# A change to a kernel

A Trainium2 kernel in Tile. Each change is traced through the code before it is run; then its result is given, and at the end why.

## The inputs

From the reference program:

~~~python
D_MODEL = 2048
BATCH = 1
SEQ = 256
DEPTH = 2
N_A_LAYERS = DEPTH // 2
N_B_LAYERS = DEPTH - N_A_LAYERS
RW_HEAD = 64
RW_HEADS = D_MODEL // RW_HEAD
RW_DECAY_LORA = max(32, int(round(1.8 * D_MODEL ** 0.5 / 32)) * 32)
RW_A_LORA = max(32, int(round(1.8 * D_MODEL ** 0.5 / 32)) * 32)
RW_GATE_LORA = max(32, int(round(0.6 * D_MODEL ** 0.8 / 32)) * 32)
RW_GN_EPS = RW_HEAD * 1e-5
MLA_HEAD_V = 128
MLA_HEADS = D_MODEL // MLA_HEAD_V
MLA_NOPE = 128
MLA_ROPE = 64
MLA_Q_LORA = D_MODEL // 4
MLA_KV_LORA = 512
ROPE_THETA = 10000.0
BLOCK_Q = 128
FFN_HIDDEN = 4 * D_MODEL
NORM_EPS = 1e-6
N_MOD = 6
kernel_name = "yoco_rwkv7_mla_sandwich_adaln"
~~~

The reference program's inputs, by name, type and shape:

~~~text
x: float32 [1, 256, 2048]
c: float32 [1, 2048]
positions: int32 [1, 256]
ada_w: float32 [2, 2048, 12288]
ada_b: float32 [2, 12288]
norm_g: float32 [2, 4, 2048]
mlp_up: float32 [2, 2048, 8192]
mlp_down: float32 [2, 8192, 2048]
rw_mu: float32 [1, 6, 2048]
rw_rkv: float32 [1, 3, 2048, 2048]
rw_w0: float32 [1, 2048]
rw_w1: float32 [1, 2048, 96]
rw_w2: float32 [1, 96, 2048]
rw_a0: float32 [1, 2048]
rw_a1: float32 [1, 2048, 96]
rw_a2: float32 [1, 96, 2048]
rw_g1: float32 [1, 2048, 256]
rw_g2: float32 [1, 256, 2048]
rw_kk: float32 [1, 2048]
rw_ka: float32 [1, 2048]
rw_rk: float32 [1, 32, 64]
rw_lnx: float32 [1, 2, 2048]
rw_o: float32 [1, 2048, 2048]
mla_dq: float32 [1, 2048, 512]
mla_qnorm: float32 [1, 512]
mla_uq: float32 [1, 512, 16, 192]
mla_o: float32 [1, 2048, 2048]
kv_in_g: float32 [2048]
kv_down: float32 [2048, 576]
kv_norm: float32 [512]
kv_uk: float32 [512, 16, 128]
kv_uv: float32 [512, 16, 128]
~~~

## The kernel

This version passes the check below. Parts that the changes do not touch are left out, as marked.

~~~python
import math
from itertools import chain
from contextlib import ExitStack, nullcontext
import numpy as np
import concourse.bass as bass
import concourse.tile as tile
from concourse import mybir
from concourse._compat import with_exitstack
from concourse.masks import make_identity
F32 = mybir.dt.float32
F32R = mybir.dt.float32r
I32 = mybir.dt.int32
# ... lines 13 to 16 left out
P = 128
D = 2048
KT = D // P
T = 256
# ... lines 21 to 27 left out
EPS = 1e-6
# ... lines 29 to 34 left out
RATE_M = 0.68
# ... lines 36 to 38 left out
KO = 12
LONG = 3
WB = 2
WB_MLP = 4
WB_MLA = 4
MORE_MLP = 3
MORE_MLA = 0
EARLY = 3
# ... lines 47 to 50 left out
COLS = {}
def _cols():
    at = 0
# ... lines 54 to 62 left out
def trunk_kernel(ctx: ExitStack, tc: tile.TileContext, a, out, dbg=None):
    nc = tc.nc
    PE, DVE, ACT, POOL, SP = nc.tensor, nc.vector, nc.scalar, nc.gpsimd, nc.sync
    def pool(stack, name, bufs, **kw):
        return stack.enter_context(tc.tile_pool(name=name, bufs=bufs, reuse_waits="tile", **kw))
    cp = pool(ctx, "cp", 1)
    wp = pool(ctx, "wp", 3)
    sp = pool(ctx, "sp", 2)
    banks = {}
    split = {}
# ... lines 73 to 75 left out
    def psum(stack, **n):
        banks.clear()
        for k, b in n.items():
            banks[k] = pool(stack, f"ps_{k}", b, space=PSUM)
    def pbank(name="pjt"):
        return banks["pj"].tile([P, 512], F32, tag="pj", name=name)
    def rbank(name="rwt"):
        return banks["rw"].tile([P, 512], F32, tag="rw", name=name)
    ident = cp.tile([P, P], F32, name="ident")
# ... lines 85 to 89 left out
    def col(name, i):
        c0 = COLS[name] + i
        return pcol[:, c0 : c0 + 1]
    def cols(name, i, n):
        c0 = COLS[name] + i
        return pcol[:, c0 : c0 + n]
# ... lines 96 to 106 left out
    def rsqrt(x, n, tag, scale=1.0):
# ... lines 108 to 125 left out
    def hilo(hi, lo, x, eng=DVE):
        ACT.copy(hi, x)
        return eng.tensor_sub(lo, x, hi.bitcast(F32))
    room_for = [None]
    def load(src, n=2048, ahead=False):
        raw = room_for[0]() if room_for[0] else None
        if raw is not None:
            SP.dma_start(raw[:, :n], src)
            return raw
        more = split.get("more")
        if more and not ahead:
            split["turn"] += 1
        raw = (more if more and not ahead and split["turn"] > EARLY else wp).tile([P, 2048], F32, tag="raw", name="raw")
        SP.dma_start(raw[:, :n], src)
        return raw
    ada_it = [iter(())]
    rate = [0.0]
    due = [0.0]
    def pump(n):
        due[0] += n
        while due[0] >= 1:
# ... lines 147 to 153 stand in the diff
            m = min(part, n - c0)
            if room:
                hi, lo = room()
# ... lines 157 to 163 stand in the diff
    def mm3(ps, lh, ll, rh, rl, start, stop):
        PE.matmul(ps, lh, rh, start=start, stop=False)
        PE.matmul(ps, lh, rl, start=False, stop=False)
        PE.matmul(ps, ll, rh, start=False, stop=stop)
    def mm3w(ps, wh, wl, xh, xl, start, stop):
        PE.matmul(ps, wh, xh, start=start, stop=False)
        PE.matmul(ps, wh, xl, start=False, stop=False)
        PE.matmul(ps, wl, xh, start=False, stop=stop)
    def up_unit(src, xh, xl, ps):
        for half, (hi, lo) in enumerate(unit(src)):
            for j in range(8):
                kt = half * 8 + j
                s = slice(j * P, (j + 1) * P)
                mm3w(ps, hi[:, s], lo[:, s], xh[:, kt, :], xl[:, kt, :], kt == 0, kt == KT - 1)
    def down_units(srcs, xh, xl, pss, kts, stop=True):
        n = len(kts)
        at = 0
        for src in srcs:
            for hi, lo in unit(src):
                for j in range(2):
                    kt = kts[at]
                    s = slice(j * 512, (j + 1) * 512)
                    for t in range(2):
                        q = slice(t * P, (t + 1) * P)
                        mm3(pss[t], xh[:, kt, q], xl[:, kt, q], hi[:, s], lo[:, s], at == 0, stop and at == n - 1)
                    at += 1
    def part_products(ps, t, kt, part, xh, xl, start, stop):
        q = slice(t * P, (t + 1) * P)
# ... lines 192 to 203 stand in the diff
    DVE.tensor_scalar(ce, ce, 1.0, None, ALU.add)
    DVE.reciprocal(ce, ce)
    DVE.tensor_mul(cact, cols("c", 0, KT), ce)
    sel = cp.tile([P, 1], F32, name="sel")
    SP.dma_start(sel, a["sel"])
    mods = {}
    for l in range(2):
        for m in range(6):
            mods[l, m] = cp.tile([P, KT], F32, name=f"mod{l}{m}")
    def mod_cols(l, m, cb, acc):
        ps = banks["ad"].tile([P, 512], F32, tag="ad", name="modc")
        for j in range(4):
            PE.matmul(ps[:, j : j + 1], acc[:, j * P : (j + 1) * P], sel, start=True, stop=True)
        kt = cb * 4
        DVE.tensor_add(mods[l, m][:, kt : kt + 4], ps[:, 0:4], cols("ada_b", (l * 6 + m) * KT + kt, 4))
    def ada_pe(l, m, cb, c32, pool):
        ps = banks["ad"].tile([P, 512], F32, tag="ad", name="adap")
        for g in range(4):
            raw = load(a["ada"][m, cb, g], ahead=True)
# ... lines 223 to 231 left out
    hold = [None]
    half_done = [False]
    done = set()
    def ada_steps(crow):
        for at, (l, m) in enumerate(ADA_LATER):
            part = sp.tile([P, KT, 2], F32, tag="adpart", name="adpart")
            for kt in range(KT):
                raw = load(a["adat"][at, kt], ahead=True)
# ... lines 240 to 251 left out
    def settle():
        rate[0] = 0.0
        if half_done[0]:
            next(ada_it[0])
    def need(*lm):
        while not done.issuperset(lm):
            next(ada_it[0])
    def gate_rows(l, m, g):
        gc = sp.tile([P, KT], F32, tag="gc", name="gc")
        DVE.tensor_mul(gc, mods[l, m], cols("norm_g", (l * 4 + g) * KT, KT))
        for n in range(4):
            ps = rbank("grow")
            for j in range(4):
                kt = n * 4 + j
                PE.matmul(ps[:, j * P : (j + 1) * P], gc[:, kt : kt + 1].broadcast_to([P, P]), ident,
                          start=True, stop=True)
            yield n, ps
# ... lines 269 to 273 left out
    def big(name):
        return ap_.tile([P, 2, D], F32, tag="big", name=name)
    def sums(tag, n, width, eps=EPS):
        ss = sp.tile([P, 2, n + 1], F32, tag=tag, name=tag)
        POOL.memset(ss[:, :, n : n + 1], width * eps)
        return ss
    def rstd(ss, t, width, tag):
        v = sp.tile([P, 1], F32, tag=tag + "v", name="rrv")
        DVE.tensor_reduce(v, ss[:, t, :], AX.X, ALU.add)
        return rsqrt(v, 1, tag, math.sqrt(width))
    x_in = a["x"].rearrange("(t p) d -> p t d", p=P)
    junk_p = [None]
# ... lines 286 to 291 stand in the diff
        splits(s0, WB)
        p1 = pool(s0, "p1", 1)
        XS = []
        xs0 = p1.tile([P, 4, 4, T], F32R, tag="xs0", name="xs")
        def xs_at(w, z, kt):
            return XS[kt // 4][:, 2 * w + z, kt % 4, :]
        with ExitStack() as s1:
            p2 = pool(s1, "p2", 1)
            p3 = pool(s1, "p3", 1)
            s1b = s1.enter_context(ExitStack())
            p6 = pool(s1b, "p6", 3)
            junk_p[0] = p3
            V = big("V")
            spots, spot_at = [], [0]
            def spot():
                b_ = max(len(XS), 1)
                at = spot_at[0] % (3 + 2 * (4 - b_))
# ... lines 309 to 313 left out
                    t_ = p1.tile([P, 2, 2048], F32, tag=f"xs{b_}", name="early")
# ... lines 315 to 330 left out
            ss = sums("ssx", 2, D)
            for t in range(2):
                for n in range(2):
                    square_sum(x[:, t, n * 1024 : (n + 1) * 1024], ss[:, t, n : n + 1])
                rs = rstd(ss, t, D, "rn")
                DVE.tensor_scalar(x[:, t, :], x[:, t, :], rs, None, ALU.mult)
            A = cp.tile([P, KT], F32, name="A0")
# ... lines 338 to 358 left out
            for cb in range(4):
                for z, n in (("lwa", 8 * DL), ("lg1", 1024)):
                    raw = load(a[z][cb], n)
                    lw_un[z] = [p3.tile([P, n], F32R, tag=z + "hl"[e], name=z, bufs=1) for e in range(2)]
                    hilo(*lw_un[z], raw[:, :n])
                at = iter(())
                if cb < 3:
                    at = chain(ada_pe(0, 1, cb + 1, c32, p3), ada_pe(0, 0, cb + 1, c32, p3))
                ks = slice(cb * 4, cb * 4 + 4)
                xsv[cb] = [p3.tile([P, 4, T], F32R, tag=f"xsv{z}", name="xsv", bufs=XV) for z in range(2)]
                XS.append(p1.tile([P, 4, 4, T], F32R, tag=f"xs{cb}", name="xs") if cb else xs0)
                spots.clear()
                spot_at[0] = 0
                DVE.scalar_tensor_tensor(A[:, ks], mods[0, 1][:, ks], 1.0, cols("norm_g", cb * 4, 4), ALU.add, ALU.mult)
# ... lines 373 to 382 left out
                        xs = p6.tile([P, T], F32, tag="xs", name="xs")
# ... lines 384 to 434 left out
        with ExitStack() as s2:
# ... lines 436 to 461 left out
                        hi = split["hi"].tile([P, 1024], F32R, tag="whi", name="whi")
                        lo = split["lo"].tile([P, 1024], F32R, tag="wlo", name="wlo")
# ... lines 464 to 474 left out
            def rwkv_tile(i):
# ... lines 476 to 678 left out
                py = banks["py"].tile([P, 512], F32, tag="py", name="py")
# ... lines 680 to 733 left out
                rstd = rsqrt(var, 4, "gn")
# ... lines 735 to 765 left out
            flying, nxt, steps = [], 0, 0
            fill, owed, pace = iter(()), 0.0, 16 / STAGGER
            while nxt < KT or flying:
                if nxt < KT and len(flying) < LONG and steps >= STAGGER * nxt:
# ... lines 770 to 775 left out
                    else:
                        o_h = p1.tile([P, KT, T], F32R, tag="xs0", name="oh")
                        o_l = p1.tile([P, KT, T], F32R, tag="xs1", name="ol")
                        yo = p1.tile([P, KT, T], F32R, tag="xs2", name="yo").bitcast(F32).rearrange(
# ... lines 780 to 783 left out
                for g_ in list(flying):
                    if next(g_, 0) == 0:
                        flying.remove(g_)
                owed += pace if flying else 48
                while owed >= 1:
                    owed -= 1
                    next(fill, 0)
            for _ in fill:
                pass
            for i in range(KO, KT):
                split_o(i)
# ... lines 795 to 896 stand in the diff
            elif bi is None:
                ACT.activation(h, ps[:, :T], AF.Copy, scale=s)
# ... lines 899 to 921 stand in the diff
                u = m2.tile([P, T], F32, tag="u", name="u")
                ACT.activation(u, ps[:, :T], AF.Relu)
# ... lines 924 to 987 stand in the diff
                if last:
                    need((l, 5))
                    G = m2.tile([P, D], F32, tag="uh", name="G")
# ... lines 991 to 1004 stand in the diff
                            r.block(t, n, pss[t], True)
                            continue
                        y = ya[:, t, n * 512 : (n + 1) * 512]
                        if g == 0:
# ... lines 1009 to 1021 stand in the diff
                if g < 7:
# ... lines 1023 to 1030 stand in the diff
        posf = cp.tile([P, 2], F32, name="posf")
        DVE.tensor_copy(posf, posi)
        freq = cp.tile([P, 32], F32, name="freq")
        SP.dma_start(freq, a["freq"])
        ang = cp.tile([P, 2, 2, 32], F32, name="ang")
        for t in range(2):
            DVE.tensor_scalar(ang[:, 1, t, :], freq, posf[:, t : t + 1], None, ALU.mult)
# ... lines 1038 to 1042 left out
        nt = cp.tile([P, 2, 2, 32], F32, name="nt")
        for w, off in ((0, 0.25), (1, 0.0)):
            DVE.tensor_scalar(nt[:, w, :, :], ang[:, 1, :, :], 1.0 / (2 * math.pi), off, ALU.mult, ALU.add)
        DVE.tensor_scalar(nt, nt, MAGIC, None, ALU.add)
        DVE.tensor_scalar(nt, nt, MAGIC, None, ALU.subtract)
        DVE.tensor_copy(ang[:, 0, :, :], ang[:, 1, :, :])
        for cst in (C1, C2, C3):
            DVE.scalar_tensor_tensor(ang, nt, -cst, ang, ALU.mult, ALU.add)
        DVE.tensor_scalar(ang[:, 0, :, :], ang[:, 0, :, :], math.pi / 2, None, ALU.add)
        PI = float(np.nextafter(np.float32(math.pi), np.float32(0)))
# ... lines 1053 to 1075 stand in the diff
            si = cs[:, 1, t, :].unsqueeze(1).broadcast_to([P, H, 32])
            tab = q2.tile([P, 2, 8, 32], F32, tag="rope", name="rope")
            ta, tb = tab[:, 0, :H, :], tab[:, 1, :H, :]
            s1, s2 = src[:, :, 0:32], src[:, :, 32:64]
# ... lines 1080 to 1082 left out
            DVE.tensor_mul(ta, s2, co)
            DVE.tensor_mul(tb, s1, si)
            DVE.tensor_add(dst[:, :, 32:64], ta, tb)
# ... lines 1086 to 1093 stand in the diff
                for t in range(2):
                    square_sum(pss[t], ss[:, t, 0:1])
                for t in range(2):
                    DVE.tensor_scalar(cn[:, t, :], pss[t], rstd(ss, t, C_LORA, "rn"), None, ALU.mult)
                for j in range(4):
# ... lines 1099 to 1105 stand in the diff
                for half, (hi, lo) in enumerate(unit(src)):
                    for j in range(2):
                        kt = k * 4 + half * 2 + j
                        s = slice(j * 512, (j + 1) * 512)
# ... lines 1110 to 1167 stand in the diff
            for t in range(2):
                PE.transpose(pt_[:, t * 64 : t * 64 + 64], kc_[:, t * P : (t + 1) * P], ident[:64, :64])
            latent(pc, "qnorm", cqT)
            kr = q2.tile([P, 2, P], F32, tag="kr", name="kr")
            for t in range(2):
                rope(kr[:, t, :64].unsqueeze(1), pt_[:, t * 64 : t * 64 + 64].unsqueeze(1), t, 1)
                DVE.tensor_copy(kr[:, t, 64:], kr[:, t, :64])
            ps = rbank("trk")
            for t in range(2):
# ... lines 1177 to 1190 stand in the diff
                rope(qr[:, t, :].rearrange("p (h d) -> p h d", h=8), pss[t].rearrange("p (h d) -> p h d", h=8), t, 8)
            for j in range(4):
                ps = rbank("trq")
                for t in range(2):
                    PE.transpose(ps[:, t * P : (t + 1) * P], qr[:, t, j * P : (j + 1) * P], ident)
                ACT.copy(qrT[:, n * 4 + j, :], ps[:, :T])
# ... lines 1197 to 1202 left out
        SP.dma_start(dmask, a["dmask"])
        def head(h, ku, qu):
            j = h % 4
            pkq = pbank("pkq")
            for w, (un, ct) in enumerate(((ku, ckT), (qu, cqT))):
                hi, lo = un[j // 2]
                for kt in range(4):
                    s = slice((j % 2) * 512 + kt * P, (j % 2) * 512 + (kt + 1) * P)
                    mm3w(pkq[:, w * T : (w + 1) * T], hi[:, s], lo[:, s], ct[0][:, kt, :], ct[1][:, kt, :], kt == 0, kt == 3)
# ... lines 1212 to 1218 stand in the diff
                nk = (t + 1) * P
                PE.matmul(o, kq[:, q], kq[:, :nk], start=True, stop=False)
                PE.matmul(o, qrT[rp, h // 2, t * P : (t + 1) * P], krT[rp, :nk], start=False, stop=True)
            dg = psc.rearrange("p (b k) -> p b k", b=2)[:, :, 0:P]
            DVE.tensor_tensor(dg, dg, dmask.unsqueeze(1).broadcast_to([P, 2, P]), ALU.add)
            mx = qs.tile([P, 2], F32, tag="mx", name="mx", bufs=2)
            DVE.tensor_reduce(mx[:, 0:1], psc[:, 0:P], AX.X, ALU.max)
            DVE.tensor_reduce(mx[:, 1:2], psc[:, P : 3 * P], AX.X, ALU.max)
            DVE.tensor_scalar(mx, mx, -SCALE, None, ALU.mult)
            pr = q2.tile([P, 3 * P], F32, tag=("cn", "rope")[h % 2], name="pr")
            sm = qs.tile([P, 2], F32, tag="sm", name="sm", bufs=2)
            for t in range(2):
                o = slice(t * P, t * P + (t + 1) * P)
                ACT.activation(pr[:, o], psc[:, o], AF.Exp, scale=SCALE, bias=mx[:, t : t + 1], accum_out=sm[:, t : t + 1])
            DVE.reciprocal(sm, sm)
            for t in range(2):
                o = slice(t * P, t * P + (t + 1) * P)
                DVE.tensor_scalar(pr[:, o], pr[:, o], sm[:, t : t + 1], None, ALU.mult)
            ppt = rbank("ppt")
            for b in range(3):
# ... lines 1239 to 1245 stand in the diff
        rate[0] = RATE_H
        for hg in range(4):
            ku = unit(a["uk"][hg])
            for half in range(2):
                if half == 0:
                    qu = unit(a["uqn"][hg])
                for h in (hg * 4 + half * 2, hg * 4 + half * 2 + 1):
                    head(h, ku, qu)
        if dbg:
# ... lines 1255 to 1264 stand in the diff
def _down(w):
    K, N = w.shape
    return np.ascontiguousarray(w.reshape(K // 512, 4, P, N // 512, 512).transpose(3, 0, 2, 1, 4)).reshape(N // 512, K // 512, P, 2048)
def _consts():
# ... lines 1269 to 1271 left out
    parts = [
# ... lines 1273 to 1279 left out
    return np.concatenate(parts, axis=1).astype(np.float32)
def layouts(x, c, positions, ada_w, ada_b, norm_g, mlp_up, mlp_down,
# ... lines 1282 to 1322 left out
    def heads(w):
# ... lines 1324 to 1345 left out
~~~

## The check

Each version is built for the chip and then run in the instruction-level simulator with its race detector on. The run must end, and the outputs must be finite and agree with the reference within bounds. A version can fail by a data race, a semaphore race, a deadlock, NaN or inf, wrong values, a read of memory that it has not written, or a refusal by the build. The simulator fills memory that was never written with NaN and refuses most reads of bytes that still belong to an earlier tile. Tile gives a tile its slot at its first write; tiles of one tag take their slots in the order in which the code first writes them, while other ready work may be reordered; a deadlock over slots is found when the kernel is built.

## Change 1, to the kernel above

~~~diff
--- before.py
+++ after.py
@@ -147,7 +147,7 @@
             due[0] -= 1
             if next(ada_it[0], 0) == 0:
                 return
-    def unit(src, n=2048, part=1024, room=None):
+    def unit(src, n=2048, part=1024, room=None, eng=(DVE,)):
         raw = load(src, n)
         parts = []
         for c0 in range(0, n, part):
@@ -157,7 +157,7 @@
             else:
                 hi = split["hi"].tile([P, 1024], F32R, tag="whi", name="whi")
                 lo = split["lo"].tile([P, 1024], F32R, tag="wlo", name="wlo")
-            hilo(hi[:, :m], lo[:, :m], raw[:, c0 : c0 + m])
+            hilo(hi[:, :m], lo[:, :m], raw[:, c0 : c0 + m], eng[len(parts) % len(eng)])
             parts.append((hi, lo))
             pump(rate[0])
         return parts
@@ -192,12 +192,12 @@
         hi, lo, at = part
         s = slice(at * 512, at * 512 + 512)
         mm3(ps, xh[:, kt, q], xl[:, kt, q], hi[:, s], lo[:, s], start, stop)
-    def down_halves(srcs, xh, xl, pss, kts, first):
-        parts = [p_ for src in srcs for p_ in unit(src)]
+    def down_halves(blocks, xh, xl, kts):
         with tc.manual_schedule(engines={mybir.EngineType.PE}):
             for t in range(2):
-                for at, kt in enumerate(kts):
-                    part_products(pss[t], t, kt, (*parts[at // 2], at % 2), xh, xl, first and at == 0, at == len(kts) - 1)
+                for parts, pss, first in blocks:
+                    for at, kt in enumerate(kts):
+                        part_products(pss[t], t, kt, (*parts[at // 2], at % 2), xh, xl, first and at == 0, at == len(kts) - 1)
     cact = cp.tile([P, KT], F32, name="cact")
     ce = cp.tile([P, KT], F32, name="ce")
     ACT.activation(ce, cols("c", 0, KT), AF.Exp, scale=-1.0)
@@ -286,6 +286,139 @@
     def square_sum(x, dst):
         j = junk_p[0].tile([P, 1024], mybir.dt.bfloat16, tag="junk", name="junk", bufs=1)
         ACT.activation(j[:, : x.shape[-1]], x, AF.Square, accum_out=dst)
+    class Residual:
+        def __init__(self, x, G, yG):
+            self.x, self.G, self.yG = x, G, yG
+            self.ss = sums("ss", 4, D)
+            self.xs = sums("ssx", 2, D)
+        def block(self, t, n, ps, more):
+            s = slice(n * 512, (n + 1) * 512)
+            y = ps
+            if more:
+                y = self.yG[:, t, s]
+                DVE.tensor_add(y, ps, y)
+            square_sum(y, self.ss[:, t, n : n + 1])
+            DVE.tensor_mul(self.yG[:, t, s], y, self.G[:, s])
+        def update(self, t, then=None):
+            rs = rstd(self.ss, t, D, "rn")
+            w = 512 if then else 1024
+            for n in range(D // w):
+                s = slice(n * w, (n + 1) * w)
+                DVE.scalar_tensor_tensor(self.x[:, t, s], self.yG[:, t, s], rs, self.x[:, t, s], ALU.mult, ALU.add)
+                if then:
+                    then(t, s)
+                else:
+                    square_sum(self.x[:, t, s], self.xs[:, t, n : n + 1])
+        def last(self, blocks, more, nxt, early):
+            heads = []
+            with tc.manual_schedule(engines={mybir.EngineType.PE}):
+                for t in range(2):
+                    for n, pss in blocks:
+                        self.block(t, n, pss[t], more)
+                    self.update(t)
+                    rx = rstd(self.xs, t, D, f"rx{t}")
+                    if early and t == 0:
+                        nxt.early((DVE, POOL))
+                    for h_ in heads:
+                        for _ in h_:
+                            pass
+                    heads.append(nxt.head(t, rx))
+                    next(heads[t])
+                for _ in heads[1]:
+                    pass
+    def transposes(lhs, rhs, g):
+        ps = rbank("trt")
+        for j in range(4):
+            kt = g * 4 + j
+            PE.matmul(ps[:, j * P : (j + 1) * P], lhs[:, kt * P : (kt + 1) * P], rhs, start=True, stop=True)
+        return ps
+    def affine4(t, g, ps, sc, bi, hi, lo):
+        q, ks = slice(t * P, (t + 1) * P), slice(g * 4, g * 4 + 4)
+        h = room["hc"].tile([P, 4, P], F32, tag="hc", name="hc", bufs=2)
+        for j in range(4):
+            o, kt = slice(j * P, (j + 1) * P), g * 4 + j
+            s, b = sc[:, kt : kt + 1], None if bi is None else bi[:, kt : kt + 1]
+            if j % 2 == t and t + g:
+                DVE.tensor_scalar(h[:, j, :], ps[:, o], s, b, ALU.mult, ALU.bypass if bi is None else ALU.add)
+            elif bi is None:
+                ACT.activation(h[:, j, :], ps[:, o], AF.Copy, scale=s)
+            else:
+                ACT.activation(h[:, j, :], ps[:, o], AF.Identity, scale=s, bias=b)
+        hilo(hi[:, ks, q], lo[:, ks, q], h)
+    def mod_scale(l, m, g):
+        need((l, m - 1), (l, m))
+        A = cp.tile([P, KT], F32, name=f"A{l}{m}")
+        DVE.scalar_tensor_tensor(A, mods[l, m], 1.0, cols("norm_g", (l * 4 + g) * KT, KT), ALU.add, ALU.mult)
+        return A
+    room = {}
+    def stay():
+        psum(ctx, pj=2, rw=6)
+        junk_p[0] = pool(ctx, "junk", 1, side="right")
+        split["hi"] = split["lo"] = pool(ctx, "split4", WB_MLP, side="right")
+        room["h"] = pool(ctx, "h", 1, side="right")
+        room["hc"] = pool(ctx, "hc", 1, side="right")
+    def room_h(z, shape=(KT, T), dt=F32R, name="hin"):
+        return room["h"].tile([P, *shape], dt, tag="h" + z, name=name)
+    class Head:
+        def __init__(self, x, srcs, make):
+            self.x, self.srcs, self.make = x, srcs, make
+            self.parts, self.trs, self.rx = [], {}, {}
+        def early(self, engs):
+            self.sc, self.bi = self.make()
+            for k in range(2):
+                self.parts += unit(self.srcs[k], eng=engs)
+        def affine(self, t, g):
+            affine4(t, g, self.trs[t, g], self.sc, self.bi, self.hh, self.hl)
+        def products(self, t, g):
+            for kt in range(4 * g, 4 * g + 4):
+                part_products(self.pss[t], t, kt, (*self.parts[kt // 2], kt % 2), self.hh, self.hl, kt == 0, kt == KT - 1)
+        def head(self, t, rx):
+            if t == 0:
+                self.hh, self.hl = room_h("h"), room_h("l")
+                self.pss = [pbank("phd") for t in range(2)]
+            self.rx[t] = rx
+            dg = room["hc"].tile([P, P], F32, tag="dg", name="dg", bufs=2)
+            DVE.tensor_scalar(dg, ident, rx, None, ALU.mult)
+            for g in range(4):
+                self.trs[t, g] = transposes(self.x[:, t, :], dg, g)
+            self.affine(t, 0)
+            self.products(t, 0)
+            yield
+            for g in range(1, 4):
+                self.affine(t, g)
+            self.products(t, 1)
+        def rest(self, rooms):
+            with tc.manual_schedule(engines={mybir.EngineType.PE}):
+                for k in (2, 3):
+                    self.parts += unit(self.srcs[k], room=rooms[k - 2], eng=(DVE, POOL))
+                for t in range(2):
+                    for g in (2, 3):
+                        self.products(t, g)
+    def proj_tail(w, xh, xl, r, l, m, g, kts, over, keep, spare, nxt):
+        blocks = []
+        for n in range(4):
+            pss = [rbank(f"po{t}") for t in range(2)]
+            srcs = [w[n, k] for k in range(kts[0] // 4, 4)]
+            if n < 4 - over:
+                down_units(srcs, xh, xl, pss, kts)
+                for t in range(2):
+                    r.block(t, n, pss[t], kts[0])
+            else:
+                at = len(srcs) - keep
+                down_units(srcs[:at], xh, xl, pss, kts[: 4 * at], False)
+                parts = [p_ for src in srcs[at:] for p_ in unit(src, room=spare if n == 3 else None)]
+                blocks.append((n, pss, parts, at == 0))
+            if n == 0:
+                need((l, m))
+                for n_, ps in gate_rows(l, m, g):
+                    ACT.copy(r.G[:, n_ * 512 : (n_ + 1) * 512], ps)
+            if n == 1:
+                settle()
+        nxt.early((POOL,))
+        down_halves([b_[2:0:-1] + b_[3:] for b_ in blocks], xh, xl, kts[4 * at :])
+        r.last([b_[:2] for b_ in blocks], kts[0], nxt, False)
+    def mlp_head(l, x):
+        return Head(x, a["up0"][l], lambda: (mod_scale(l, 4, 2), mods[l, 3]))
     with ExitStack() as s0:
         sps, sz = (s0.enter_context(ExitStack()) for _ in range(2))
         psum(sps, pv=4, lr=2, rw=1, ad=1)
@@ -795,102 +928,37 @@
             if dbg:
                 dbg("oT", oT)
         sz.close()
-        with ExitStack() as s3:
-            psum(s3, pj=4, rw=4)
-            xr = big("xr")
-            for t in range(2):
-                SP.dma_start(xr[:, t, :], x_in[:, t, :])
-            junk_p[0] = pool(ctx, "junk", 1, side="right")
-            G0 = p1.tile([P, KT, T], F32R, tag="xs3", name="G0").bitcast(F32).rearrange("p k c -> p (k c)")
-            split["more"] = pool(s3, "more", 3)
-            split["turn"] = EARLY
-            class Residual:
-                def __init__(self, x, G, yG):
-                    self.x, self.G, self.yG = x, G, yG
-                    self.ss = sums("ss", 4, D)
-                    self.xs = sums("ssx", 2, D)
-                def block(self, t, n, ps, more):
-                    s = slice(n * 512, (n + 1) * 512)
-                    y = ps
-                    if more:
-                        y = self.yG[:, t, s]
-                        DVE.tensor_add(y, ps, y)
-                    square_sum(y, self.ss[:, t, n : n + 1])
-                    DVE.tensor_mul(self.yG[:, t, s], y, self.G[:, s])
-                def update(self, t, then=None):
-                    rs = rstd(self.ss, t, D, "rn")
-                    w = 512 if then else 1024
-                    for n in range(D // w):
-                        s = slice(n * w, (n + 1) * w)
-                        DVE.scalar_tensor_tensor(self.x[:, t, s], self.yG[:, t, s], rs, self.x[:, t, s], ALU.mult, ALU.add)
-                        if then:
-                            then(t, s)
-                        else:
-                            square_sum(self.x[:, t, s], self.xs[:, t, n : n + 1])
-                def last(self, n, pss, more):
-                    self.block(0, n, pss[0], more)
-                    self.update(0)
-                    self.block(1, n, pss[1], more)
-                    rs = [rstd(self.xs, 0, D, "rx0")]
-                    self.update(1)
-                    rs.append(rstd(self.xs, 1, D, "rx1"))
-                    return rs
-            def proj_tail(w, xh, xl, x, l, m, g, G, yG, kts=list(range(KT))):
-                r = Residual(x, G, yG)
-                for n in range(4):
-                    k = ("pj", "sc" if "sc" in banks else "pj")[n % 2]
-                    pss = [banks[k].tile([P, 512], F32, tag=k, name=f"po{t}") for t in range(2)]
-                    srcs = [w[n, k] for k in range(kts[0] // 4, 4)]
-                    if n < 3:
-                        down_units(srcs, xh, xl, pss, kts)
-                    else:
-                        at = max(len(srcs) - split["keep"], 0)
-                        down_units(srcs[:at], xh, xl, pss, kts[: 4 * at], False)
-                        down_halves(srcs[at:], xh, xl, pss, kts[4 * at :], at == 0)
-                    if n == 0:
-                        need((l, m))
-                        for n_, ps in gate_rows(l, m, g):
-                            ACT.copy(G[:, n_ * 512 : (n_ + 1) * 512], ps)
-                    if n == 1:
-                        settle()
-                    if n == 2:
-                        split["more"] = None
-                    if n < 3:
-                        for t in range(2):
-                            r.block(t, n, pss[t], kts[0])
-                return r.last(3, pss, kts[0])
-            split["keep"] = 1
-            settle()
-            rx = proj_tail(a["wo"], o_h, o_l, xr, 0, 2, 1, G0, yo, list(range(KO, KT)))
+        xr = big("xr")
+        for t in range(2):
+            SP.dma_start(xr[:, t, :], x_in[:, t, :])
+        G0 = p1.tile([P, KT, T], F32R, tag="xs3", name="G0").bitcast(F32).rearrange("p k c -> p (k c)")
+        settle()
+        few = split["hi"]
+        stay()
+        four, split["hi"] = split["hi"], few
+        split["lo"] = few
+        spares = []
+        def spare():
+            if not spares:
+                z_ = room_h("l", (4, 1024), name="spare")
+                spares.extend([(z_[:, 0], z_[:, 1]), (z_[:, 2], z_[:, 3])])
+            return spares.pop(0)
+        nxt = mlp_head(0, xr)
+        early = nxt.early
+        def early4(engs):
+            split["hi"] = split["lo"] = four
+            early(engs)
+        nxt.early = early4
+        proj_tail(a["wo"], o_h, o_l, Residual(xr, G0, yo), 0, 2, 1, list(range(KO, KT)), 2, 1, spare, nxt)
     x = xr
     if dbg:
         dbg("x1", x)
-    def transposes(lhs, rhs, g, k="rw"):
-        ps = banks[k].tile([P, 512], F32, tag=k, name="trt")
-        for j in range(4):
-            kt = g * 4 + j
-            PE.matmul(ps[:, j * P : (j + 1) * P], lhs[:, kt * P : (kt + 1) * P], rhs, start=True, stop=True)
-        return ps
-    def affine4(t, g, ps, sc, bi, hi, lo, tp):
-        q, ks = slice(t * P, (t + 1) * P), slice(g * 4, g * 4 + 4)
-        h = tp.tile([P, 4, P], F32, tag="hc", name="hc", bufs=2)
-        for j in range(4):
-            o, kt = slice(j * P, (j + 1) * P), g * 4 + j
-            s, b = sc[:, kt : kt + 1], None if bi is None else bi[:, kt : kt + 1]
-            if j % 2 == t:
-                DVE.tensor_scalar(h[:, j, :], ps[:, o], s, b, ALU.mult, ALU.bypass if bi is None else ALU.add)
-            elif bi is None:
-                ACT.activation(h[:, j, :], ps[:, o], AF.Copy, scale=s)
-            else:
-                ACT.activation(h[:, j, :], ps[:, o], AF.Identity, scale=s, bias=b)
-        hilo(hi[:, ks, q], lo[:, ks, q], h, POOL)
-    def to_channels(xn, sc, bi, hi, lo, tp, tags=("rw",), kts=range(KT)):
-        for kt in kts:
-            k = tags[kt % len(tags)]
-            ps = banks[k].tile([P, 512], F32, tag=k, name="trx")
+    def to_channels(xn, sc, bi, hi, lo):
+        for kt in range(KT):
+            ps = rbank("trx")
             for t in range(2):
                 PE.transpose(ps[:, t * P : (t + 1) * P], xn[:, t, kt * P : (kt + 1) * P], ident)
-            h = tp.tile([P, 2, T], F32, tag="hc", name="hc", bufs=2)[:, 0, :]
+            h = room["hc"].tile([P, 2, T], F32, tag="hc", name="hc", bufs=2)[:, 0, :]
             s, b = sc[:, kt : kt + 1], None if bi is None else bi[:, kt : kt + 1]
             if kt % 4 == 3:
                 DVE.tensor_scalar(h, ps[:, :T], s, b, ALU.mult, ALU.bypass if bi is None else ALU.add)
@@ -899,23 +967,13 @@
             else:
                 ACT.activation(h, ps[:, :T], AF.Identity, scale=s, bias=b)
             hold[0] = hilo(hi[:, kt, :], lo[:, kt, :], h).ins
-    def mod_scale(l, m, g):
-        need((l, m - 1), (l, m))
-        A = cp.tile([P, KT], F32, name=f"A{l}{m}")
-        DVE.scalar_tensor_tensor(A, mods[l, m], 1.0, cols("norm_g", (l * 4 + g) * KT, KT), ALU.add, ALU.mult)
-        return A
-    def mlp(l, x, rx, ada_rate, aside=None):
+    def mlp(l, x, begun, ada_rate, nxt=None, aside=None):
         with ExitStack() as s:
-            psum(s, rw=5, pj=3)
-            mh = pool(s, f"mlc{l}", 1)
             m2 = pool(s, f"mlq{l}", 2)
             mp = pool(s, f"mlp{l}", 1)
             ya = mp.tile([P, 2, D], F32, name="ya")
             split["more"] = pool(s, "more", MORE_MLP)
             split["turn"] = 0
-            split["hi"] = split["lo"] = pool(s, "split", WB_MLP, side="right")
-            split["keep"] = 2
-            m3 = pool(s, f"mlh{l}", 1)
             us = {}
             def relu2(g, j, ps):
                 uh, ul = us[g]
@@ -924,64 +982,44 @@
                 q = m2.tile([P, T], F32, tag="q", name="q", bufs=1)
                 ACT.activation(uh[:, j, :], u, AF.Square)
                 DVE.tensor_mul(q, u, u)
-                return DVE.tensor_sub(ul[:, j, :], q, uh[:, j, :].bitcast(F32)).ins
+                return DVE.tensor_sub(ul[:, j, :], q, uh[:, j, :].bitcast(F32))
             def spare():
                 z = "uu"[len(spares) % 2] + "hl"[len(spares) % 2]
                 spares.append(m2.tile([P, 2, 1024], F32R, tag=z, name="spare"))
                 return spares[-1][:, 0], spares[-1][:, 1]
             spares = []
             def begin():
-                A = mod_scale(l, 4, 2)
-                parts = [p_ for k in range(2) for p_ in unit(a["up0"][l, k])]
+                begun.rest([spare, spare])
                 us[0] = [m2.tile([P, 8, T], F32R, tag="u" + z, name="u" + z) for z in "hl"]
-                pss = [pbank("pup") for t in range(2)]
-                trs = {}
-                def turn(t, gs):
-                    if 0 in gs:
-                        dg[t] = mh.tile([P, P], F32, tag="dg", name="dg", bufs=2)
-                        turned.append(DVE.tensor_scalar(dg[t], ident, rx[t], None, ALU.mult).ins)
-                    for g in gs:
-                        trs[t, g] = transposes(x[:, t, :], dg[t], g)
-                def products(t, g):
-                    for kt in range(4 * g, 4 * g + 4):
-                        part_products(pss[t], t, kt, (*parts[kt // 2], kt % 2), hh, hl, kt == 0, kt == KT - 1)
-                dg, turned = {}, []
-                with tc.manual_schedule(engines={mybir.EngineType.PE}):
-                    for t in range(2):
-                        turn(t, range(4))
-                        for g in range(4):
-                            affine4(t, g, trs[t, g], A, mods[l, 3], hh, hl, mh)
-                            if g < 2:
-                                products(t, g)
-                    with tc.issue_after(turned[1]):
-                        for k in (2, 3):
-                            parts += unit(a["up0"][l, k], room=spare)
-                    for t in range(2):
-                        for g in (2, 3):
-                            products(t, g)
                 for t in range(2):
-                    u = mh.tile([P, 512], F32, tag="hc", name="u0", bufs=2)
-                    ACT.activation(u, pss[t], AF.Relu)
+                    u = room["hc"].tile([P, 512], F32, tag="hc", name="u0", bufs=2)
+                    ACT.activation(u, begun.pss[t], AF.Relu)
                     ACT.activation(u, u, AF.Square)
                     ps = rbank("tru")
                     for j in range(4):
                         o = slice(j * P, (j + 1) * P)
                         PE.transpose(ps[:, o], u[:, o], ident)
                     q = slice(t * P, (t + 1) * P)
-                    made = hilo(us[0][0][:, 0:4, q], us[0][1][:, 0:4, q], ps.rearrange("p (j t) -> p j t", j=4)).ins
-            hh = m3.tile([P, KT, T], F32R, tag="hh", name="hh")
-            hl = m3.tile([P, KT, T], F32R, tag="hl", name="hl")
+                    hilo(us[0][0][:, 0:4, q], us[0][1][:, 0:4, q], ps.rearrange("p (j t) -> p j t", j=4))
             begin()
+            hh, hl = begun.hh, begun.hl
             def up(g):
                 if g:
                     us[g] = [m2.tile([P, 8, T], F32R, tag="u" + z, name="u" + z) for z in "hl"]
                 for j in range(0 if g else 4, 8):
                     if g == 0 and j == 7:
                         rate[0] = ada_rate
-                        hold[0] = made
+                        hold[0] = made.ins
                     ps = pbank("pup")
                     up_unit(a["up"][l, g * 8 + j], hh, hl, ps[:, :T])
                     made = relu2(g, j, ps)
+            def room_part():
+                if not rooms:
+                    for z in "hl":
+                        z_ = room_h(z, (4, 1024), name="spare")
+                        rooms.extend([(z_[:, 0], z_[:, 1]), (z_[:, 2], z_[:, 3])])
+                return rooms.pop(0)
+            rooms = []
             def down(g):
                 uh, ul = us.pop(g)
                 last = g == 7
@@ -991,14 +1029,15 @@
                     for n, ps in gate_rows(l, 5, 3):
                         ACT.copy(G[:, n * 512 : (n + 1) * 512], ps)
                     r = Residual(x, G, ya)
+                blocks = []
                 for n in range(4):
                     pss = [rbank("pd0"), rbank("pd1")]
                     if last and n == 2:
                         settle()
                     srcs = [a["dn"][l, g, n, k] for k in range(2)]
-                    if last and n == 3:
-                        down_halves(srcs, uh, ul, pss, list(range(8)), True)
-                        break
+                    if last and n > 1:
+                        blocks.append((n, pss, [p_ for src in srcs for p_ in unit(src, room=room_part if n == 3 else None)], True))
+                        continue
                     down_units(srcs, uh, ul, pss, list(range(8)))
                     for t in range(2):
                         if last:
@@ -1009,13 +1048,16 @@
                             ACT.copy(y, pss[t])
                         else:
                             DVE.tensor_add(y, pss[t], y)
-                if last and l == 0:
-                    return r.last(3, pss, True)
                 if last:
+                    down_halves([b_[2:0:-1] + b_[3:] for b_ in blocks], uh, ul, list(range(8)))
+                if last and nxt:
+                    r.last([b_[:2] for b_ in blocks], True, nxt, True)
+                elif last:
                     def store(t, s):
                         SP.dma_start(out.rearrange("(t p) d -> p t d", p=P)[:, t, s], x[:, t, s])
                     for t in range(2):
-                        r.block(t, 3, pss[t], True)
+                        for n, pss, _, _ in blocks:
+                            r.block(t, n, pss[t], True)
                         r.update(t, store)
             up(0)
             for g in range(8):
@@ -1023,8 +1065,8 @@
                     up(g + 1)
                 if g == 0 and aside:
                     aside()
-                rx = down(g)
-            return rx
+                down(g)
+            split["more"] = None
     def rotary_tables():
         posi = cp.tile([P, 2], I32, name="posi")
         SP.dma_start(posi, a["pos"])
@@ -1053,23 +1095,17 @@
         DVE.tensor_scalar(ang, ang, PI, -PI, ALU.min, ALU.max)
         ACT.activation(cs.rearrange("p w t f -> p (w t f)"), ang.rearrange("p w t f -> p (w t f)"), AF.Sin)
     cs = cp.tile([P, 2, 2, 32], F32, name="cs")
-    rx = mlp(0, x, rx, RATE_M, rotary_tables)
+    begun = Head(x, a["kvd"], lambda: (cols("kv_in_g", 0, KT), None))
+    mlp(0, x, nxt, RATE_M, begun, rotary_tables)
     if dbg:
         dbg("x2", x)
-    rate[0] = 0.0
     with ExitStack() as s4:
-        psum(s4, pj=2, rw=2, sc=2, po=2)
         qa = pool(s4, "qa", 1)
         o_h = qa.tile([P, KT, T], F32R, name="o1h")
         o_l = qa.tile([P, KT, T], F32R, name="o1l")
-        ckcq = qa.tile([P, 4, 4, T], F32R, tag="ckcq", name="ckcq")
-        ckT, cqT = [ckcq[:, z] for z in range(2)], [ckcq[:, 2 + z] for z in range(2)]
         qs = pool(s4, "qs", 1)
         qv = pool(s4, "qv", 1)
         q2 = pool(s4, "q2", 1)
-        split["hi"] = split["lo"] = pool(s4, "split", WB_MLA)
-        q0 = pool(s4, "q0", 1)
-        split["more"], split["keep"] = None, 2
         q3 = pool(s4, "q3", 2)
         def rope(dst, src, t, H):
             co = cs[:, 0, t, :].unsqueeze(1).broadcast_to([P, H, 32])
@@ -1086,8 +1122,6 @@
         krT = qs.tile([P, T], F32, name="krT")
         if True:
             xn = qv.tile([P, 2, D], F32, tag="xv", name="xn1")
-            hsh = o_h
-            hsl = o_l
             def latent(pss, gname, dst):
                 ss = sums("ssl", 1, C_LORA)
                 cn = q2.tile([P, 2, 512], F32, tag="cn", name="cn")
@@ -1099,7 +1133,7 @@
                     ps = rbank("trc")
                     for t in range(2):
                         PE.transpose(ps[:, t * P : (t + 1) * P], cn[:, t, j * P : (j + 1) * P], ident)
-                    h = q2.tile([P, 2, T], F32, tag="hc", name="hc", bufs=2)[:, 0, :]
+                    h = room["hc"].tile([P, 2, T], F32, tag="hc", name="hc", bufs=2)[:, 0, :]
                     ACT.activation(h, ps[:, :T], AF.Copy, scale=col(gname, j))
                     hilo(dst[0][:, j, :], dst[1][:, j, :], h)
             def down_part(src, xh, xl, pss, k):
@@ -1110,58 +1144,33 @@
                         for t in range(2):
                             q = slice(t * P, (t + 1) * P)
                             mm3(pss[t], xh[:, kt, q], xl[:, kt, q], hi[:, s], lo[:, s], kt == 0, kt == KT - 1)
-            def pair(k):
-                return [banks[k].tile([P, 512], F32, tag=k, name=f"pl{t}") for t in range(2)]
-            pc = pair("pj")
+            def pair(bank):
+                return [bank(f"pl{t}") for t in range(2)]
             spares = []
-            def spare_part():
+            def spare():
                 if not spares:
-                    for z in "hl":
-                        room = q0.tile([P, 4, 1024], F32R, tag="h" + z, name="spare")
-                        spares.extend([(room[:, 0], room[:, 1]), (room[:, 2], room[:, 3])])
+                    z_ = qa.tile([P, 4, 1024], F32R, tag="ckcq", name="spare")
+                    spares.extend([(z_[:, 0], z_[:, 1]), (z_[:, 2], z_[:, 3])])
                 return spares.pop(0)
-            parts = [p_ for k in range(2) for p_ in unit(a["kvd"][k])]
-            trs, dg, turned = {}, {}, []
-            def turn(t, gs):
-                if 0 in gs:
-                    dg[t] = q2.tile([P, P], F32, tag="dg", name="dg", bufs=2)
-                    turned.append(DVE.tensor_scalar(dg[t], ident, rx[t], None, ALU.mult).ins)
-                for g in gs:
-                    trs[t, g] = transposes(x[:, t, :], dg[t], g, ("rw", "sc", "po")[g % 3])
-            def products(t, g):
-                for kt in range(4 * g, 4 * g + 4):
-                    part_products(pc[t], t, kt, (*parts[kt // 2], kt % 2), hsh, hsl, kt == 0, kt == KT - 1)
-            with tc.manual_schedule(engines={mybir.EngineType.PE}):
-                for t in range(2):
-                    turn(t, range(4))
-                    for g in range(4):
-                        affine4(t, g, trs[t, g], cols("kv_in_g", 0, KT), None, hsh, hsl, q2)
-                        if g < 2:
-                            products(t, g)
-                with tc.issue_after(turned[1]):
-                    for k in (2, 3):
-                        parts += unit(a["kvd"][k], room=spare_part)
-                for t in range(2):
-                    for g in (2, 3):
-                        products(t, g)
+            begun.rest([spare, None])
             for t in range(2):
                 for n in range(2):
                     s = slice(n * 1024, (n + 1) * 1024)
-                    DVE.tensor_scalar(xn[:, t, s], x[:, t, s], rx[t], None, ALU.mult)
-            hh = q0.tile([P, KT, T], F32R, tag="hh", name="h1h")
-            hl = q0.tile([P, KT, T], F32R, tag="hl", name="h1l")
+                    DVE.tensor_scalar(xn[:, t, s], x[:, t, s], begun.rx[t], None, ALU.mult)
             A1 = mod_scale(1, 1, 0)
-            to_channels(xn, A1, mods[1, 0], hh, hl, q2, ("rw", "po"))
-            latent(pc, "kv_norm", ckT)
-            pc = pair("sc")
+            to_channels(xn, A1, mods[1, 0], o_h, o_l)
+            ckcq = qa.tile([P, 4, 4, T], F32R, tag="ckcq", name="ckcq")
+            ckT, cqT = [ckcq[:, z] for z in range(2)], [ckcq[:, 2 + z] for z in range(2)]
+            latent(begun.pss, "kv_norm", ckT)
+            pc = pair(rbank)
             rate[0] = RATE_L
             for k in range(4):
-                down_part(a["dq"][k], hh, hl, pc, k)
-            pk_ = banks["po"].tile([P, 512], F32, tag="po", name="pkr")
+                down_part(a["dq"][k], o_h, o_l, pc, k)
+            pk_ = rbank("pkr")
             (kh, kl), = unit(a["kvr"], 1024)
             for kt in range(KT):
                 s = slice(kt * 64, kt * 64 + 64)
-                mm3w(pk_[:64, :T], kh[:, s], kl[:, s], hsh[:, kt, :], hsl[:, kt, :], kt == 0, kt == KT - 1)
+                mm3w(pk_[:64, :T], kh[:, s], kl[:, s], begun.hh[:, kt, :], begun.hl[:, kt, :], kt == 0, kt == KT - 1)
             kc_ = q2.tile([64, T], F32, tag="kq", name="kc_", bufs=2)
             ACT.copy(kc_, pk_[:64, :T])
             pt_ = rbank("pkt")
@@ -1177,14 +1186,14 @@
                 PE.transpose(ps[:, t * P : (t + 1) * P], kr[:, t, :], ident)
             ACT.copy(krT, ps[:, :T])
         V1 = qv.tile([P, 2, D], F32, tag="xv", name="V1")
-        qrT = q0.tile([P, 8, T], F32, tag="hh", name="qrT")
+        qrT = room_h("h", (8, T), F32, "qrT")
         def value(n):
-            pss = pair(("pj", "sc")[n % 2])
+            pss = pair((pbank, rbank)[n % 2])
             down_units([a["uv"][n]], ckT[0], ckT[1], pss, list(range(4)))
             for t in range(2):
                 ACT.copy(V1[:, t, n * 512 : (n + 1) * 512], pss[t])
         def rotary_query(n):
-            pss = pair(("pj", "sc")[n % 2])
+            pss = pair((pbank, rbank)[n % 2])
             down_units([a["uqr"][n]], cqT[0], cqT[1], pss, list(range(4)))
             qr = q2.tile([P, 2, 512], F32, tag="cn", name="qr")
             for t in range(2):
@@ -1212,7 +1221,7 @@
             kq = q2.tile([P, 512], F32, tag="kq", name="kq", bufs=2)
             ACT.copy(kq, pkq)
             rp = slice((h % 2) * 64, (h % 2) * 64 + 64)
-            psc = banks["sc"].tile([P, 512], F32, tag="sc", name="psc")
+            psc = rbank("psc")
             for t in range(2):
                 q = slice(T + t * P, T + (t + 1) * P)
                 o = psc[:, t * P : t * P + (t + 1) * P]
@@ -1239,7 +1248,7 @@
                 PE.transpose(ppt[:, b * P : (b + 1) * P], pr[:, b * P : (b + 1) * P], ident)
             pt = q3.tile([P, 3 * P], F32, tag="pt", name="pt")
             ACT.copy(pt, ppt[:, : 3 * P])
-            po = banks["po"].tile([P, 512], F32, tag="po", name="po")
+            po = rbank("po")
             PE.matmul(po[:, :T], V1[:, 0, h * P : (h + 1) * P], pt[:, :T], start=True, stop=False)
             PE.matmul(po[:, P:T], V1[:, 1, h * P : (h + 1) * P], pt[:, T:], start=False, stop=True)
             hilo(o_h[:, h, :], o_l[:, h, :], po[:, :T])
@@ -1255,10 +1264,19 @@
             dbg("o1h", o_h.bitcast(F32))
         rate[0] = RATE_O
         G1 = qv.tile([P, 2, D], F32, tag="xv", name="G1")[:, 0, :]
-        rx = proj_tail(a["mo"], o_h, o_l, x, 1, 2, 1, G1, qa.tile([P, 2, D], F32, tag="ckcq", name="yG1"))
+        rooms = []
+        def room_part():
+            if not rooms:
+                for z in "hl":
+                    z_ = room_h(z, (4, 1024), name="spare")
+                    rooms.extend([(z_[:, 0], z_[:, 1]), (z_[:, 2], z_[:, 3])])
+            return rooms.pop(0)
+        begun = mlp_head(1, x)
+        yG1 = qa.tile([P, 2, D], F32, tag="ckcq", name="yG1")
+        proj_tail(a["mo"], o_h, o_l, Residual(x, G1, yG1), 1, 2, 1, list(range(KT)), 1, 2, room_part, begun)
     if dbg:
         dbg("x3", x)
-    mlp(1, x, rx, 0.5)
+    mlp(1, x, begun, 0.5)
 def _up(w, kt):
     K, N = w.shape
     return np.ascontiguousarray(w.reshape(kt, P, N // P, P).transpose(2, 1, 0, 3)).reshape(N // P, P, kt * P)
~~~

### Trace

1. Hunks in order.
- `unit` gains `eng`; the `tensor_sub` of `hilo` may run on POOL, operands in SBUF.
- `down_halves` takes blocks `(parts, pss, first)`.
- `Residual`, `transposes`, `affine4` and `mod_scale` move up. New are `stay` (PSUM pj=2, rw=6; pools junk, split4, h, hc on `ctx`, right side), `room_h`, `Head` and a new `proj_tail`.
- The wo tail calls `stay()` inside s0, takes `spare` from tag hl, drops `more`, and passes over=2, keep=1.
- `to_channels` uses rw and `room["hc"]`.
- `mlp` drops its PSUM and pools mh, split, m3; `begin` calls `begun.rest`; `room_part` serves n=3 of the last down; blocks n=2,3 are deferred.
- MLA drops its PSUM, split and q0. `spare` uses tag ckcq, `to_channels` writes o_h/o_l, `qrT` takes tag hh, and sc/po move to rw.
- The mo tail passes over=1, keep=2, `room_part`.

2. Tuples. A `proj_tail` block is `(n, pss, parts, first)`. `b_[2:0:-1]` gives `(parts, pss)` and `b_[3:]` gives `(first,)`, matching the unpacking. `b_[:2]` gives `(n, pss)` for `last`. The mlp blocks have the same shape.

3. wo tail indices. KO=12, so kts=[12..15] and srcs has one entry. For n=2,3, at=0, so `down_units([], ...)` emits nothing, each block holds 2 parts and first is True. `down_halves` gets `kts[0:]` and `parts[at // 2]` reaches index 1. Start falls on at=0 and stop on at=3, in separate banks per block.

4. mo tail indices. srcs has 4 entries and only n=3 is deferred, with at=2. kts[:8] runs with stop False, then 4 parts cover kts[8:], `parts[3]` last, first False. The group starts once and stops once.

5. PSUM space. `sz.close()` precedes `stay()`, and the old `psum(s3, pj=4, rw=4)` took 8 banks at the same point. The new total 2+6 is also 8. The line that closes `sps` is left out.

6. rw slots, wo tail. n=0 holds 2 banks while `gate_rows` cycles 4 more, each freed by `ACT.copy`. Deferred n=2,3 hold 4 banks. In `last`, t=0 frees both `pss[0]`, leaving 2 held, so `head(0)` takes 4 transposes: 6 in all. Before the yield affine(0,0) frees one. t=1 frees both `pss[1]`, and draining head 0 frees the other three before `head(1)`. Each wait points to earlier code.

7. A fault in order: in the n<4-over branch `r.block(t, 0, ...)` is now written before the `if n == 0` gate rows. `block` ends with `DVE.tensor_mul(self.yG[:, t, s], y, self.G[:, s])`. The old loop placed `ACT.copy(G[...], ps)` first and `if n < 3: r.block(...)` after it. The new loop runs:
`down_units(...)`, `for t: r.block(t, n, pss[t], kts[0])`, and only then `if n == 0: need(...)`, `ACT.copy(r.G[:, n_ * 512 : ...], ps)`.
With over=2, n=0 < 2 takes the first branch. So `G[:, 0:512]` is read for t=0 and t=1 before any write.

8. Who writes G0 earlier? `G0 = p1.tile(..., tag="xs3", name="G0")` is a new tile, and no line between it and `proj_tail` writes it. `settle`, `stay`, `mlp_head` and `Residual.__init__` touch only other tiles; the last memsets ss and ssx. Dependencies follow code order, so the later copy becomes a write after this read and does not supply it. Tile gives a slot at first write, so the reader either meets a tile without a slot or bytes of the earlier xs3 tile (`XS[3]`). The question does not close.

9. The same order holds in the mo tail. There n=0 < 3, and `G1` (tag xv) is new with the slot last held by `V1`, so it is read in `block` before the copies. This comes later in the program than step 8.

10. mlp G. In `down(7)` the copies into G precede `r = Residual(x, G, ya)` and the n loop, so that read is supplied.

11. Weight slots, wo tail. Pool `few` has WB=2 per tag. n=2 holds both slots until `down_halves`, n=3 uses the two pairs from tag hl, and `early4` switches to the four-slot pool for 4 parts. `head(0)` allocates hl anew; its first write waits for the spare's readers in `down_halves`, which are earlier in code.

12. Weight slots, mlp last down. n=2 takes 4 parts, all of split4. n=3 takes rooms in hh and hl, whose last readers are in `up(7)`, written before `down(7)`. For l=0, `early` runs after `down_halves` has been written, so split4 frees. `head(0)` rewrites hh and hl after the room readers.

13. `rest`. For mlp, four `spare` tiles alternate uh and ul, two slots each, and `us[0]` follows their readers. For MLA, `[spare, None]` sends k=3 into split4, which holds parts 0 to 3. Parts 0,1 are read by products(t,0) and parts 2,3 by products(t,1), all emitted in `last`. The spare in ckcq is read in `rest`, before `ckcq` is first written.

14. mo tail slots. n=3 streams its first two sources through split4 and keeps four parts in rooms. Tag hh follows `qrT`, last read in the heads, and `early` then fills split4 after those streams are read.

15. pj slots. `begun.pss` holds both banks until the Relu in `begin` or `latent(begun.pss, ...)`. Later `pbank` calls in `up`, `value` and `head` come after those readers.

16. MLA data. o_h/o_l hold the modulated input, read by `down_part`, then are overwritten per head, which is ordered by tile tracking. `begun.hh` is read by the kvr products before `qrT` takes tag hh.

17. Engine legality. POOL's `tensor_sub` reads raw and hi in SBUF and writes lo in SBUF. The Trainium skill, PSUM — Partial Sum Buffer, states that GpSimd cannot touch PSUM; no POOL `hilo` here receives a PSUM input, and the `ps` forms keep DVE. `made.ins` is defined at j=7 from `relu2` at j=6.

18. SBUF space. `stay` adds h (32 KiB), split4 (32 KiB) and hc (about 5 KiB) while p1 and `few` are still open, and drops `more` (24 KiB). Most allocations are left out, so the total cannot be formed. A refusal for space, or for touching a slotless tile, is possible but is not shown by printed lines.

19. Weighing. Slots, indices and banks close. The read of `G[:, 0:512]` in the first `r.block` of the wo tail precedes its only writer on every schedule, and the mo tail repeats it. It ranks above the unproved build refusals of step 18. The run is expected to stop at that `tensor_mul` as a read of unwritten or foreign bytes.

Verdict before the run: it reads memory that it has not written, or goes out of bounds (chance of passing: 3 in 100).

### Result

The version read memory that it had not written, or went out of bounds.

~~~text
RuntimeError: Attempt to read data for sbuf tensor G0_9712 (id: 1520) accessed memory that's potentially conflicting with
  - xs_1421 (line 502, id: 316)
~~~

## Trying a fix

Steps 7 and 8 found this. The refused read is of G0_9712 (id 1520), by the early `r.block`; xs_1421 (line 502, id 316) is the earlier owner, likely `XS[3]`. The gate copies must precede `r.block` inside shared `proj_tail`, which also mends step 9's G1.

~~~diff
--- before.py
+++ after.py
@@ -402,6 +402,4 @@
             if n < 4 - over:
                 down_units(srcs, xh, xl, pss, kts)
-                for t in range(2):
-                    r.block(t, n, pss[t], kts[0])
             else:
                 at = len(srcs) - keep
@@ -415,4 +413,7 @@
             if n == 1:
                 settle()
+            if n < 4 - over:
+                for t in range(2):
+                    r.block(t, n, pss[t], kts[0])
         nxt.early((POOL,))
         down_halves([b_[2:0:-1] + b_[3:] for b_ in blocks], xh, xl, kts[4 * at :])
~~~

Both tails now write all four column blocks of G before the first multiply reads them. At n=0 two rw banks stay held while the gate rows use the other four, which their copies free, so six banks suffice. No tile is added, and the old build reached a data read. The remaining risk is a later fault hidden by this stop, in the new heads, spare rooms or left-out lines; the printed lifetimes close, so a pass is likelier. Chance of passing: 84 in 100.

The patched version passed the check.

The pass confirms that gate copies before `r.block` cure the fault (the patched version was not run on a chip). Both tails use this one line order, so no other place needs mending. No part of the change is given up; at n=1 `r.block` now also follows `settle()`, as before the change. The first try ties the refused read to `r.block`; the message names no instruction, so that rests on the code.

## Why change 1 failed

The rule comes from the code order and the check, which refuses most reads of bytes that still belong to an earlier tile: outside the reads it lets pass, a tile's bytes may be read only after a write under that tile's name. Before the change, `if n < 3: r.block(...)` stood after the `if n == 0` copies into G, which protected the multiply.

By the code a chip would be harmed too (not run): stale bytes would scale `yG[:, t, 0:512]`, nothing recomputes it, and `update` adds it into `x`.

The trace in hindsight. Steps 7 and 8 decided it and hold; the message settles step 8's alternative in favour of an earlier tile's bytes rather than a build refusal. Step 9's second fault lies in the same lines and is absent from the patched version. Step 18's space doubt is settled: the build accepted the kernel. Step 5 rested on the unprinted closing of `sps`, step 11 on the unprinted `splits` for two slots per tag, and step 8 on the unprinted body of `ada_steps` behind `settle`. The build raised no slot deadlock, in line with steps 6 and 11 to 15.

To carry over. When a loop is restructured and a call moves between branches, list every tile that call reads on the first trip and confirm that its first writer still stands earlier in the code, above all for a tile that reuses another tile's tag.
